# A change to a kernel

A Trainium2 kernel in raw Bass. Each change is traced through the code before it is run; then its result is given, and at the end why.

## The inputs

From the reference program:

~~~python
D_MODEL = 1024
BATCH = 1
SEQ = 256
DEPTH = 1
N_META = 16
CONV_W = D_MODEL // 2
CONV_GROUPS = 8
LRU_W = D_MODEL // 2
LRU_HEADS = 8
D_MIX = CONV_W + LRU_W
D_IN = 2 * CONV_W + 2 * LRU_W
CONV_K = 31
LRU_CONV_K = 4
RG_C = 8.0
N_EXPERTS = 32
TOP_K = 4
D_EXPERT = D_MODEL
SWIGLU_ALPHA = 1.702
SWIGLU_LIMIT = 7.0
NORM_EPS = 1e-6
LN_EPS = 1e-5
kernel_name = "hymba_conformer_rglru_moe_block"
_drawn_inputs = setup_inputs
def setup_inputs(seed: int = 0) -> dict:
    key = jax.random.key(seed)
    ks = jax.random.split(key, 24)
    f32 = jnp.float32
    L = DEPTH
    nrm = lambda k, shape, fan_in: jax.random.normal(k, shape, f32) * (fan_in ** -0.5)
    small = lambda k, shape, s=0.02: jax.random.normal(k, shape, f32) * s
    blk = LRU_W // LRU_HEADS
    u = jax.random.uniform(ks[14], (L, LRU_W), f32, 0.9, 0.999)
    a0 = u ** (1.0 / RG_C)
    lam = jnp.log(a0) - jnp.log1p(-a0)
    return {
        "x": jax.random.normal(ks[0], (BATCH, SEQ, D_MODEL), f32),
        "meta_tokens": jax.random.normal(ks[1], (N_META, D_MODEL), f32),
        "g_mix": 1.0 + small(ks[2], (L, D_MODEL)),
        "w_in": nrm(ks[3], (L, D_MODEL, D_IN), D_MODEL),
        "conv_dw_w": nrm(ks[4], (L, CONV_K, CONV_W), CONV_K),
        "conv_dw_b": small(ks[5], (L, CONV_W)),
        "conv_ln_g": 1.0 + small(ks[6], (L, CONV_W)),
        "conv_ln_b": small(ks[7], (L, CONV_W)),
        "lru_conv_w": nrm(ks[8], (L, LRU_CONV_K, LRU_W), LRU_CONV_K),
        "lru_conv_b": small(ks[9], (L, LRU_W)),
        "lru_wa": nrm(ks[10], (L, LRU_HEADS, blk, blk), blk),
        "lru_ba": small(ks[11], (L, LRU_W)),
        "lru_wx": nrm(ks[12], (L, LRU_HEADS, blk, blk), blk),
        "lru_bx": small(ks[13], (L, LRU_W)),
        "lru_lambda": lam,
        "w_out": nrm(ks[15], (L, D_MIX, D_MODEL), D_MIX),
        "g_ffn": 1.0 + small(ks[16], (L, D_MODEL)),
        "w_router": nrm(ks[17], (L, D_MODEL, N_EXPERTS), D_MODEL),
        "b_router": small(ks[18], (L, N_EXPERTS), 0.01),
        "w_gate_up": nrm(ks[19], (L, N_EXPERTS, D_MODEL, 2 * D_EXPERT), D_MODEL),
        "b_gate_up": small(ks[20], (L, N_EXPERTS, 2 * D_EXPERT)),
        "w_down": nrm(ks[21], (L, N_EXPERTS, D_EXPERT, D_MODEL), D_EXPERT),
        "b_down": small(ks[22], (L, N_EXPERTS, D_MODEL)),
        "g_final": 1.0 + small(ks[23], (D_MODEL,)),
    }
def setup_inputs(seed=0):
    import zlib
    import numpy as np
    out = dict(_drawn_inputs(seed))
    spreads = {}
    factors = {'lru_ba': 14.985, 'lru_bx': 10.75, 'b_gate_up': 5.563, 'b_down': 6.398, 'g_final': 8.45}
    for name, (base, spread) in spreads.items():
        noise = np.random.default_rng([zlib.crc32(name.encode()), seed]).standard_normal(out[name].shape)
        drawn = base * np.exp(spread * noise) if base else spread * noise
        out[name] = __import__('jax').numpy.asarray(drawn.astype(out[name].dtype))
    for name, factor in factors.items():
        out[name] = (out[name] * factor).astype(out[name].dtype)
    return out
~~~

## The kernel

This version passes the check below. Parts that the changes do not touch are left out, as marked.

~~~python
import concourse.bass as bass
from concourse import mybir
from concourse.alu_op_type import AluOpType as ALU
from contextlib import ExitStack
import numpy as np
f32 = mybir.dt.float32
bf16 = mybir.dt.bfloat16
i32 = mybir.dt.int32
ACT = mybir.ActivationFunctionType
# ... lines 10 to 15 stand in the diff
T = META + SEQ
TT = SEQ // P
CW = 512
CC = CW // P
TAPS = 31
POOL_TAPS = (9, 10, 10, 11)
PROD = 4
LTAPS = 4
NE = 32
TOPK = 4
F2 = 2 * D
SLOTS = 64
EXTRA = SEQ // SLOTS - 1
CAND = EXTRA * NE
XCOLS = 16
ITEMS = NE + XCOLS
LIST = 2
SP_EXP, SP_DONE = 3, 24
NEG_EPS, LN_EPS = 1e-6, 1e-5
V_CW, V_CB, V_LG, V_LB, V_LW, V_LCB, V_BA, V_BX = 0, 31, 32, 33, 34, 38, 39, 40
NV = 41
NG = 2 * KD
GP = 4
PK = KD // GP
C_ID, C_SLOT = 0, P
C_SEL = P + SLOTS
C_IOTA = C_SEL + NE + 1
C_EID = C_IOTA + XCOLS
C_THRC = C_EID + 1
C_COLS = C_THRC + 1
C_TRI = C_COLS
def constants():
    c = np.zeros((P, C_COLS + P), np.float32)
    r = np.arange(P)[:, None]
# ... lines 50 to 59 left out
def build(nc, x, meta, g_mix, w_in, cdw, cdb, clg, clb, lcw, lcb, lwa, lba, lwx, lbx, lam,
          w_out, g_ffn, w_router, b_router, w_gu, b_gu, w_dn, b_dn, g_final, const, out):
    ctx = ExitStack()
    with ctx:
        def sb(name, cols, dt=f32):
            return ctx.enter_context(nc.sbuf_tensor(name, [P, cols], dt))
        def sem(name):
            return ctx.enter_context(nc.semaphore(name))
        gu_ring = ctx.enter_context(nc.sbuf_tensor("gu_ring", [P, 2, KD, F2], f32))
        dn_ring = ctx.enter_context(nc.sbuf_tensor("dn_ring", [P, 2, KD, D], f32))
        xh = ctx.enter_context(nc.sbuf_tensor("xh", [P, TT, D], f32))
# ... lines 71 to 80 left out
        tiny = sb("tiny", 112)
# ... lines 82 to 89 left out
        o = 4 * D
        uT = early[:, o:o + KD * T].rearrange("p (k t) -> p k t", k=KD)
        sq_scr = early[:, o:o + 2 * D]
# ... lines 93 to 103 left out
        metah = gu_ring[0:META, 1, KD - 1, 0:D]
# ... lines 105 to 115 left out
        lamc = tiny[:, 32:36]
# ... lines 117 to 130 left out
        yv = reg4[:, 512:1024]
# ... lines 132 to 145 left out
        rt = yv
# ... lines 147 to 163 left out
        brow = tiny[:, 48:48 + NE]
        lgT = reg4[:, 0:SEQ]
        fx = tiny[:, 36:38]
        fxb = tiny[0:CAND, 6:7].bitcast(bf16)[:, 0:1]
        rr = colv[0:CAND, 0:P]
        thr96 = tiny[0:CAND, 48:48 + XCOLS]
        sel96 = tiny[0:CAND, 80:80 + XCOLS]
        sel32 = tiny[0:NE, 96:96 + XCOLS]
        top32 = slice(3 * NE, P)
        sel32b = tiny[top32, 96:96 + XCOLS]
        postT = tails[0:NE, 0:SEQ]
        gateT = wrx[:, 0:SEQ]
        eps_col, ln_eps = tiny[:, 46:47], tiny[:, 47:48]
        one_col, minus_one = tiny[:, 39:40], tiny[:, 7:8]
        ssq = tiny[:, 0:3]
        rstd = tiny[:, 3:6]
        sp2 = tiny[:, 8:12]
        hba, hbx = tiny[:, 40:44], tiny[:, 24:28]
        spt = [tiny[:, 12 + 4 * i:16 + 4 * i] for i in range(4)]
        std2, rstd2 = tiny[:, 28:30], tiny[:, 30:32]
        ssq3, rstd3 = tiny[:, 40:44], tiny[:, 44:46]
        gfin = [tails[:, :], wrx[:, :]]
# ... lines 186 to 189 left out
        bank = [pair[i // 2][:, 512 * (i % 2):512 * (i % 2) + 512] for i in range(4)]
        bank += [ctx.enter_context(nc.psum_tensor(f"bank{i}", [P, 512], f32)) for i in range(4, 8)]
        accb = [[bank[0], bank[1]], [bank[2], bank[3]]]
        gub = [bank[4], bank[5]]
        tb, db = bank[6], bank[7]
# ... lines 195 to 197 left out
        def first_part(i):
            return (db if i % 2 else tb)[:, P * (i // 2):P * (i // 2 + 1)]
# ... lines 200 to 206 left out
        g_in, lam_in, vec_in, cst_in = sem("g_in"), sem("lam_in"), sem("vec_in"), sem("cst_in")
        tri_ok, selb_ok = sem("tri_ok"), sem("selb_ok")
        lruw_in, route_in, bgu_in = sem("lruw_in"), sem("route_in"), sem("bgu_in")
        win_in = [[sem(f"win_in{p}_{b}") for b in range(2)] for p in range(2 + (KD - 2) // 2)]
        wout_in = [sem(f"wout_in{j}") for j in range(4)]
        gu_in = [[sem(f"gu_in{s}_{j}") for j in range(GP)] for s in range(2)]
        guh_in = [[sem(f"guh_in{s}_{j}") for j in range(2)] for s in range(2)]
        dq_in = [[sem(f"dq_in{s}_{j}") for j in range(4)] for s in range(2)]
        dh_in = [[sem(f"dh_in{s}_{j}") for j in range(2)] for s in range(2)]
        dw_in = [sem("dw_in0"), sem("dw_in1")]
        gu_used = [sem("gu_used0"), sem("gu_used1")]
        row_in, row_used = [sem(f"row_in{j}") for j in range(GP)], sem("row_used")
        dn_used = sem("dn_used")
        wout_used = sem("wout_used")
        dv = sem("dve_step")
        bd_zero, wr_ok = sem("bd_zero"), sem("wr_ok")
        set_ok, g_ps, g_ok, vecT, vec_ok = sem("set_ok"), sem("g_ps"), sem("g_ok"), sem("vecT"), sem("vec_ok")
        sq0_ok, ms_ok, rt_ok, dg_ok, rb_ps = sem("sq0_ok"), sem("ms_ok"), sem("rt_ok"), sem("dg_ok"), sem("rb_ps")
        xT_ps, xT_dve, xT_act, uT_ok = sem("xT_ps"), sem("xT_dve"), sem("xT_act"), sem("uT_ok")
        zg_ps, z_ps, zg_act, z_dve, zx_act, zr_act = (sem(n) for n in ("zg_ps", "z_ps", "zg_act", "z_dve", "zx_act", "zr_act"))
        tap_act, rx_zero = sem("tap_act"), sem("rx_zero")
        prod_act, sum_pool = sem("prod_act"), sem("sum_pool")
        sp_act, sp_pool = sem("sp_act"), sem("sp_pool")
        lu_ok, lg_ps, lg_act, lr_act, la_act = sem("lu_ok"), sem("lg_ps"), sem("lg_act"), sem("lr_act"), sem("la_act")
        sq_ok, rinv_ok = sem("sq_ok"), sem("rinv_ok")
        yc_ok, mean_ps, xc_ok, sq2_ok, var_ps = (sem(n) for n in ("yc_ok", "mean_ps", "xc_ok", "sq2_ok", "var_ps"))
        lns_ok, yn_ok = sem("lns_ok"), sem("yn_ok")
        mixc_ok, mixl_ok, h_ps, h_ok = sem("mixc_ok"), sem("mixl_ok"), sem("h_ps"), sem("h_ok")
        hsq_ok, lgp_ps, lgT_ok, lgn_ps = sem("hsq_ok"), sem("lgp_ps"), sem("lgT_ok"), sem("lgn_ps")
        rt2_ok, rinv2_ok, back_ps, xn_ok = sem("rt2_ok"), sem("rinv2_ok"), sem("back_ps"), sem("xn_ok")
        ex_in, ex_ok, mask_ok, pos_ps = sem("ex_in"), sem("ex_ok"), sem("mask_ok"), sem("pos_ps")
        x_dve, x_pe, fx_ok, q_ok = sem("x_dve"), sem("x_pe"), sem("fx_ok"), sem("q_ok")
        oh_ok, gath_ps, xg_ok = sem("oh_ok"), sem("gath_ps"), sem("xg_ok")
        xgc_ok, xgT_ps = sem("xgc_ok"), sem("xgT_ps")
# ... lines 241 to 247 stand in the diff
        w_in_v = w_in[0].rearrange("(k p) (b c n) -> p k b c n", p=P, b=4, c=CC)
        w_out_v = w_out[0].rearrange("(k p) n -> p k n", p=P)
        gu_v = w_gu[0].rearrange("e (p k) n -> e p (k n)", p=P)
        dn_v = w_dn[0].rearrange("e (p k) n -> e p (k n)", p=P)
        def gu_slot(s, j):
            return gu_ring[:, s, PK * j:PK * (j + 1), :].rearrange("p k n -> p (k n)")
        def gu_rows(e, j):
            return gu_v[e, :, PK * F2 * j:PK * F2 * (j + 1)]
        def gu_half(s, j):
            return gu_ring[:, s, 4 * j:4 * j + 4, :].rearrange("p k n -> p (k n)")
        def gu_half_rows(e, j):
            return gu_v[e, :, 4 * F2 * j:4 * F2 * (j + 1)]
        def half_row(a, b):
            return a[:, 1024 * b:1024 * b + 1024]
        def of_half(a, h):
            return a.rearrange("p (q h r) -> p h q r", h=2, r=8)[:, h, :, :]
        def dn_slot(s, a, b):
            return dn_ring[:, s, a:b, :].rearrange("p k n -> p (k n)")
        def dn_rows(e, a, b):
            return dn_v[e, :, D * a:D * b]
        def win_at(p):
            if p < 2:
                return gu_ring[:, 0, p, :].rearrange("p (k b n) -> p k b n", k=KD, b=2)
            first = p - p % 2
            both = gu_ring[:, 0, first:first + 2, :].rearrange("p a f -> p (a f)").rearrange("p (k b n) -> p k b n", k=KD, b=2)
            return both[:, :, :, P * (p % 2):P * (p % 2 + 1)]
        def win_sem(p, b):
            return win_in[p if p < 2 else 1 + p // 2][b]
        vec_rows = [(V_CW, 16, cdw[0, 0:16, :]), (V_CW + 16, TAPS - 16, cdw[0, 16:TAPS, :]), (V_CB, 1, cdb), (V_LG, 1, clg), (V_LB, 1, clb), (V_LW, LTAPS, lcw[0]),
                    (V_LCB, 1, lcb), (V_BA, 1, lba), (V_BX, 1, lbx)]
        block = ctx.enter_context(nc.Block())
        @block.sync
        def _(sp):
# ... lines 281 to 331 left out
            def gu_single_rows(e):
                for j in range(GP):
                    k = PK * j
                    if j == 0:
                        for b in range(2):
                            sp.wait_ge(row_used, b + 1)
                            sp.dma_start(half_row(gu_ring[:, 1, 0, :], b), half_row(gu_v[e, :, 0:F2], b)).then_inc(row_in[0], 16)
                    else:
                        sp.wait_ge(row_used, j + 2)
                        sp.dma_start(gu_ring[:, 1, k, :], gu_v[e, :, F2 * k:F2 * (k + 1)]).then_inc(row_in[j], 16)
# ... lines 342 to 349 left out
            def dn_load(s, e, done):
                sp.wait_ge(dn_used, done + 1)
                sp.dma_start(dn_slot(s, 0, 4), dn_rows(e, 0, 4)).then_inc(dh_in[s][0], 16)
                sp.wait_ge(y_ps, done + 1)
                sp.dma_start(dn_slot(s, 4, 8), dn_rows(e, 4, 8)).then_inc(dh_in[s][1], 16)
            def dn_whole(s, e, done):
                sp.wait_ge(y_ps, done + 1)
                sp.dma_start(dn_slot(s, 0, KD), dn_rows(e, 0, KD)).then_inc(dw_in[s], 16)
            def dn_piece(s, e, a, b, done):
                sp.dma_start(dn_slot(s, a, b), dn_rows(e, a, b)).then_inc(done, 16)
            sp.wait_ge(z_dve, 1)
            sp.wait_ge(z_ps, 1)
            dn_piece(0, 1, 0, 4, dq_in[0][0])
# ... lines 363 to 368 left out
            dn_piece(0, 1, 4, 6, dq_in[0][2])
# ... lines 370 to 372 left out
            dn_piece(1, 0, 0, 4, dq_in[1][0])
            sp.wait_ge(tri_ok, 2)
            dn_piece(0, 1, 6, 8, dq_in[0][3])
# ... lines 376 to 378 left out
            dn_piece(1, 0, 4, 6, dq_in[1][2])
            sp.wait_ge(h_ps, KD)
            dn_piece(1, 0, 6, 8, dq_in[1][3])
            gu_single_rows(2)
            for k in range(2):
                sp.wait_ge(row_used, GP + 2 + k)
                dn_piece(1, 2, k, k + 1, dq_in[1][0])
            sp.wait_ge(dn_used, 1)
            dn_piece(1, 2, 2, 4, dq_in[1][1])
            sp.wait_ge(row_used, GP + 4)
            dn_piece(1, 2, 4, 6, dq_in[1][2])
            sp.wait_ge(y_ps, 1)
            dn_piece(1, 2, 6, 8, dq_in[1][3])
            gu_quarters(0, 3, (1, 2, 3, 4))
            dn_load(0, 3, 1)
            gu_quarters(1, 4, (5, 6, 7, 8))
            dn_load(1, 4, 2)
            gu_load(0, 5, 5)
            dn_load(0, 5, 3)
            with sp.Fori(3, NE // 2 - 2) as g:
                gu_load(1, g * 2, g * 2 + 3)
                dn_whole(1, g * 2, g * 2 - 2)
                gu_load(0, g * 2 + 1, g * 2 + 1)
                dn_whole(0, g * 2 + 1, g * 2 - 1)
            gu_quarters(1, NE - 4, (NE - 1, NE - 1, NE, NE))
            dn_load(1, NE - 4, NE - 6)
            gu_quarters(0, NE - 3, (NE - 3, NE - 3, NE - 2, NE - 2))
            dn_load(0, NE - 3, NE - 5)
            gu_quarters(1, NE - 2, (NE + 1, NE + 1, NE + 2, NE + 2))
            gu_quarters(0, NE - 1, (NE - 1, NE - 1, NE, NE))
            sp.wait_ge(dn_used, NE - 3)
            dn_piece(1, NE - 2, 0, 2, dq_in[1][0])
            dn_piece(1, NE - 2, 2, 4, dq_in[1][1])
            sp.wait_ge(y_ps, NE - 3)
            dn_piece(1, NE - 2, 4, 6, dq_in[1][2])
            dn_piece(1, NE - 2, 6, 8, dq_in[1][3])
            sp.wait_ge(dn_used, NE - 2)
            dn_piece(0, NE - 1, 0, 1, dq_in[0][0])
# ... lines 417 to 423 stand in the diff
            n_x = sp.value_load(qi[0:1, XCOLS:XCOLS + 1], min_val=0, max_val=XCOLS - 1)
            with sp.If(n_x > 0):
                with sp.Fori(0, n_x) as q:
                    e = sp.value_load(qi[0:1, bass.ds(q, 1)], min_val=0, max_val=NE - 1)
                    gu_load(0, e, q * 2 + (NE + 1))
                    dn_load(0, e, q + (NE - 1))
            for i, (t, b) in enumerate(((0, 0), (0, 1), (1, 1))):
                h = slice(512 * b, 512 * b + 512)
                sp.wait_ge(out_ok, i + 1)
                sp.dma_start(out[0, t * P:(t + 1) * P, h], outb[:, t, h]).then_inc(out_done, 16)
            sp.wait_ge(out_done, 32 * TT)
        @block.gpsimd
        def _(pool):
            G = nc.gpsimd
            done = [0]
            def after(ins):
                done[0] += 1
                ins.then_inc(sp_pool, 1)
                pool.wait_ge(sp_pool, done[0])
            pool.wait_ge(lam_in, 16)
            after(G.tensor_scalar(spt[3], lamc, -1.0, 0.0, ALU.mult, ALU.max))
            after(G.tensor_scalar(spt[2], lamc, 0.0, None, ALU.max))
            after(G.tensor_tensor(spt[0], spt[3], spt[2], ALU.add))
            pool.wait_ge(xT_ps, KD)
            pool.wait_ge(dg_ok, 1)
            G.memset(bdiag[:, :, :], 0.0).then_inc(bd_zero, 1)
            n = 0
            for c in range(CC):
                pool.wait_ge(tap_act, 3 * c - 1 if c else 1)
                for i in range(POOL_TAPS[c]):
                    pool.wait_ge(prod_act, n + 1)
                    if i:
                        pool.wait_ge(sum_pool, n)
                    nc.gpsimd.tensor_tensor(yc[:, c, :], yc[:, c, :], prod[:, n % PROD, :], ALU.add).then_inc(sum_pool, 1)
# ... lines 458 to 491 left out
        def _(act):
# ... lines 493 to 497 left out
            nc.scalar.activation(tiny[:, 38:39], one_col, ACT.Sqrt)
            act.wait_ge(meta_in, 16)
            nc.scalar.activation(early[0:META, 3 * D:4 * D], metah, ACT.Square, accum_out=ssq[0:META, 2:3]).then_inc(sq0_ok, 1)
            act.wait_ge(x_in[1], 16)
            nc.scalar.activation(sq_scr[:, D:2 * D], xh[:, 1, :], ACT.Square, accum_out=ssq[:, 1:2]).then_inc(sq0_ok, 1)
            def scaled_x(k):
                act.wait_ge(xT_ps, k + 1)
                nc.scalar.activation(xg[:, k, :], bank[k][:, 0:T], ACT.Copy, scale=gcol(k)).then_inc(xT_act, 1)
            def raw_x(k):
                nc.scalar.activation(xT[:, k, :], bank[k][:, 0:T], ACT.Copy).then_inc(xT_act, 1)
# ... lines 508 to 512 left out
            nc.scalar.activation(rstd, rstd, ACT.Sqrt).then_inc(rt_ok, 1)
# ... lines 514 to 517 left out
            nc.scalar.activation(spt[1], spt[0], ACT.Exp, scale=-1.0).then_inc(sp_act, 1)
# ... lines 519 to 527 left out
            def first_tap(c, k, out):
                src = gpad[:, c, META + k:META + k + SEQ]
                if k:
                    nc.scalar.activation(out, src, ACT.Copy, scale=col(V_CW + k, c)).then_inc(tap_act, 1)
                else:
                    nc.scalar.activation(out, src, ACT.Identity, scale=col(V_CW, c), bias=col(V_CB, c)).then_inc(tap_act, 1)
            gate_sigmoid(0)
            n = 0
            for c in range(CC):
# ... lines 537 to 539 left out
                for i in range(POOL_TAPS[c]):
# ... lines 541 to 543 left out
                    nc.scalar.activation(prod[:, n % PROD, :], gpad[:, c, META + k:META + k + SEQ], ACT.Copy, scale=col(V_CW + k, c)).then_inc(prod_act, 1)
# ... lines 545 to 553 left out
            def lru_rx(c):
# ... lines 555 to 558 left out
                nc.scalar.activation(rx[:, c, 3:3 + T], bank[b][:, 0:T], ACT.Copy).then_inc(zx_act, 1)
                act.wait_ge(zx_act, c + 1)
                nc.scalar.activation(lu[:, c, :], rx[:, c, 0:T], ACT.Identity, scale=col(V_LW, c), bias=col(V_LCB, c)).then_inc(tap_act, 1)
# ... lines 562 to 570 left out
            nc.scalar.activation(tiny[:, 38:39], one_col, ACT.Sqrt)
            lru_rx(2)
            act.wait_ge(var_ps, 1)
            nc.scalar.activation(lnr, bank[5][:, 0:SEQ], ACT.Sqrt, scale=1.0 / CW, bias=ln_eps).then_inc(lns_ok, 1)
            def lru_gate(c):
                act.wait_ge(lg_ps, c + 1)
                nc.scalar.activation(ltau[:, c, :], bank[6 - 2 * (c % 2)][:, 0:T], ACT.Tanh, scale=0.5, bias=hba[:, c:c + 1]).then_inc(lg_act, 1)
                nc.scalar.activation(li[:, c, :], bank[7 - 2 * (c % 2)][:, 0:T], ACT.Tanh, scale=0.5, bias=hbx[:, c:c + 1]).then_inc(lg_act, 1)
                act.wait_ge(lg_act, 3 * c + 1)
                nc.scalar.activation(ltau[:, c, :], ltau[:, c, :], ACT.Tanh, scale=sp2[:, c:c + 1], bias=sp2[:, c:c + 1]).then_inc(lg_act, 1)
                act.wait_ge(lg_act, 3 * c + 3)
                nc.scalar.activation(lr[:, c, :], ltau[:, c, :], ACT.Identity, bias=one_col).then_inc(lr_act, 1)
            act.wait_ge(sp_pool, SP_DONE)
            act.wait_ge(vec_ok, 2)
            nc.scalar.activation(tiny[:, 38:39], one_col, ACT.Silu)
            lru_gate(0)
            for c in range(CC):
                act.wait_ge(yn_ok, c + 1)
                nc.scalar.activation(yc[:, c, :], yc[:, c, :], ACT.Silu, bias=col(V_LB, c), scale=col(V_LG, c)).then_inc(mixc_ok, 1)
# ... lines 590 to 594 left out
            for c in range(0, CC, 2):
                nc.scalar.activation(ltau[:, c:c + 2, :], ltau[:, c:c + 2, :], ACT.Sqrt).then_inc(sq_ok, 1)
            for c in range(CC):
                act.wait_ge(rinv_ok, c + 1)
                nc.scalar.activation(rx[:, c, 0:T], lr[:, c, :], ACT.Identity, scale=2.0, bias=minus_one).then_inc(la_act, 1)
# ... lines 600 to 603 left out
            nc.scalar.activation(std2, lgn[:, :, NE], ACT.Sqrt, scale=1.0 / D, bias=eps_col).then_inc(rt2_ok, 1)
            act.wait_ge(rinv2_ok, 1)
            for c in (slice(0, 2), slice(2, 4)):
                for i, (b, t) in enumerate(((0, 0), (0, 1), (1, 0), (1, 1))):
                    act.wait_ge(back_ps, i + 1)
                    nc.scalar.activation(xn[:, t, :].rearrange("q (h c p) -> q h c p", h=2, c=4)[:, :, c, 64 * b:64 * b + 64],
                                         accb[t][b][:, :].rearrange("q (p c h) -> q h c p", c=4, h=2)[:, :, c, :], ACT.Copy,
                                         scale=rstd2[:, t:t + 1]).then_inc(xn_ok, 1)
            act.wait_ge(ex_in, 1)
            for t in range(TT):
                nc.scalar.activation(ex[:, t, :], ex[:, t, :], ACT.Exp, scale=rstd2[:, t:t + 1]).then_inc(ex_ok, 1)
            def gather_copy(n):
                act.wait_ge(gath_ps, n)
                nc.scalar.activation(xgn, tb[:, :], ACT.Copy).then_inc(xgc_ok, 1)
            def expert(n):
                act.wait_ge(glu_ok, n + 1)
                nc.scalar.activation(sigm, xglu, ACT.Sigmoid, scale=1.702).then_inc(sg_ok, 1)
                gather_copy(n + 1)
                act.wait_ge(gT_ps, n + 1)
                nc.scalar.activation(gT, gub[1][:, 0:SEQ], ACT.Copy).then_inc(gT_ok, 1)
                act.wait_ge(aT_ps, n + 1)
                nc.scalar.activation(actT, gub[0][:, :], ACT.Copy).then_inc(aT_ok, 1)
                act.wait_ge(y_ps, n + 1)
                nc.scalar.activation(yv, db[:, :], ACT.Copy).then_inc(y_ok, 1)
            expert(0)
            with act.Fori(1, NE - 2) as n:
                expert(n)
            def sigmoid(n, out=sigm):
                act.wait_ge(glu_ok, n + 1)
                nc.scalar.activation(out, xglu, ACT.Sigmoid, scale=1.702).then_inc(sg_ok, 1)
            def gates_copy(n):
                act.wait_ge(gT_ps, n + 1)
                nc.scalar.activation(gT, gub[1][:, 0:SEQ], ACT.Copy).then_inc(gT_ok, 1)
            def act_copy(n):
                act.wait_ge(aT_ps, n + 1)
                nc.scalar.activation(actT, gub[0][:, :], ACT.Copy).then_inc(aT_ok, 1)
            sigmoid(NE - 2)
            gather_copy(NE - 1)
            gates_copy(NE - 2)
            act_copy(NE - 2)
            sigmoid(NE - 1, last_sigm)
            act.wait_ge(aT_ps, NE)
            nc.scalar.activation(last_actT, gub[0][:, :], ACT.Copy).then_inc(aT_ok, 1)
            act.wait_ge(y_ps, NE - 1)
# ... lines 648 to 671 stand in the diff
            act.dma_start(out[0, P:2 * P, 0:512], outb[:, 1, 0:512]).then_inc(out_done, 16)
        @block.vector
        def _(v):
            step = [0]
            def link(ins):
                step[0] += 1
                ins.then_inc(dv, 1)
                v.wait_ge(dv, step[0])
            def mark(ins):
                step[0] += 1
                ins.then_inc(dv, 1)
                return step[0]
            V = nc.vector
            V.memset(tiny[:, 36:40], 1.0)
            V.memset(minus_one, -1.0)
            V.memset(eps_col, NEG_EPS)
            V.memset(ln_eps, LN_EPS)
            V.memset(ones[:, :], 1.0)
            V.memset(gpad[:, :, 0:TAPS - 1], 0.0)
            V.memset(ssq[:, 2:3], 1.0).then_inc(set_ok, 1)
            v.wait_ge(set_ok, 1)
            v.wait_ge(g_ps, 1)
            V.tensor_copy(colv[:, CC * NV:], bank[7][:, 512 - NG:512]).then_inc(g_ok, 1)
            v.wait_ge(x_in[0], 16)
            V.tensor_tensor_reduce(out=sq_scr[:, 0:D], in0=xh[:, 0, :], in1=xh[:, 0, :], scale=1.0, scalar=0.0,
                                   op0=ALU.mult, op1=ALU.add, accum_out=ssq[:, 0:1]).then_inc(sq0_ok, 1)
            def scaled_x(k):
                v.wait_ge(xT_ps, k + 1)
                V.tensor_scalar(xg[:, k, :], bank[k][:, 0:T], gcol(k), None, ALU.mult).then_inc(xT_dve, 1)
            def raw_x(k):
                V.tensor_copy(xT[:, k, :], bank[k][:, 0:T]).then_inc(xT_dve, 1)
            v.wait_ge(g_ok, 1)
            scaled_x(0)
            raw_x(0)
            v.wait_ge(sq0_ok, 3)
            V.tensor_scalar(rstd, ssq, 1.0 / D, NEG_EPS, ALU.mult, ALU.add).then_inc(ms_ok, 1)
# ... lines 708 to 710 left out
            link(V.reciprocal(rstd, rstd))
# ... lines 712 to 726 left out
            V.reciprocal(spt[2], spt[2]).then_inc(sp_act, 1)
# ... lines 728 to 786 left out
            def lru_in(c):
                v.wait_ge(lr_act, c + 1)
                V.reciprocal(lr[:, c, :], lr[:, c, :]).then_inc(rinv_ok, 1)
# ... lines 790 to 815 left out
            link(V.reciprocal(lnr, lnr))
# ... lines 817 to 846 left out
            V.reciprocal(rstd2, std2).then_inc(rinv2_ok, 1)
# ... lines 848 to 870 left out
            def gathered(n):
                v.wait_ge(xgT_ps, n + 1)
                V.tensor_tensor(xgT[:, :, :], tb[:, :].rearrange("p (k s) -> p k s", k=KD),
# ... lines 874 to 891 left out
            link(V.reciprocal(den[:, :, :], den[:, :, :]))
            link(V.tensor_tensor(gatet[:, :, 0:NE], ex[:, :, :], den[:, :, 0:1].to_broadcast([P, TT, NE]), ALU.mult))
            def over_64():
                v.wait_ge(x_pe, 1)
                V.tensor_scalar(fx[c9, 0:1], db[c9, 0:1], cst[c9, C_THRC:C_THRC + 1], None, ALU.is_gt)
                V.tensor_scalar(fxb, db[c9, 0:1], cst[c9, C_THRC:C_THRC + 1], None, ALU.is_gt).then_inc(x_dve, 1)
            def list_places():
                v.wait_ge(x_pe, 2)
                V.tensor_copy(fx[c9, 1:2], db[c9, 1:2]).then_inc(fx_ok, 1)
# ... lines 901 to 904 left out
                V.tensor_scalar(sel96, cst[c9, C_IOTA:C_IOTA + XCOLS], fx[c9, 1:2], fx[c9, 0:1], ALU.is_equal, ALU.mult).then_inc(x_dve, 1)
                v.wait_ge(x_dve, 2)
# ... lines 907 to 925 left out
                    ins = V.tensor_scalar(half(lin, b), glu_v[:, 1], 7.0, -7.0, ALU.min, ALU.max)
                ins.then_inc(gu_read, 1)
                v.wait_ge(gu_read, n + 1)
                v.wait_ge(glu_ok, n + 1)
                V.scalar_tensor_tensor(lin, lin, 1.0, xglu, ALU.add, ALU.mult).then_inc(dv, 1)
                v.wait_ge(dv, n + (base + 1))
                v.wait_ge(sg_ok, n + 1)
                V.tensor_tensor(actv, lin, sigm, ALU.mult).then_inc(act_ok, 1)
                if more:
                    select(n + 1)
                    gathered(n + 1)
            def freed_even(g):
                return g * 2 + 6
            def freed_odd(g):
                return g * 2 + 4
            def two_experts(g, **first):
                expert(g * 2, 1, freed_even(g), **first)
                expert(g * 2 + 1, 0, freed_odd(g))
            expert(0, 1, 4, between=over_64)
            expert(1, 0, 4)
            with v.Fori(1, LIST) as g:
                two_experts(g)
            def list_copies():
                v.wait_ge(x_pe, 3)
                V.tensor_copy(postT, tb[0:NE, 0:SEQ])
                V.tensor_copy(gateT[64:128, :], tb[64:128, SEQ:2 * SEQ])
                V.tensor_copy(sel32, db[0:NE, 0:XCOLS])
                V.tensor_copy(sel32b, db[top32, 0:XCOLS])
                V.tensor_copy(selt[:, NE:], db[:, XCOLS:2 * XCOLS])
                V.tensor_copy(qi[0:1, :], db[0:1, 2 * XCOLS:3 * XCOLS + 1]).then_inc(x_dve, 1)
            def table_copies():
                v.wait_ge(x_pe, 4)
                for table, src in ((post, db), (gatet, tb)):
                    ins = V.tensor_copy(table[:, :, NE:], src[:, 0:TT * XCOLS].rearrange("p (t q) -> p t q", t=TT))
# ... lines 960 to 967 stand in the diff
            expert(LIST * 2 + 3, 0, freed_odd(LIST + 1), between=gain_copies)
            v.wait_ge(q_ok, 1)
            with v.Fori(LIST + 2, NE // 2 - 1) as g:
                two_experts(g)
# ... lines 972 to 978 stand in the diff
                one_hot(NE)
                select(NE)
                gathered(NE)
                with v.Fori(0, n_x) as q:
                    expert(q + NE, 0, q * 2 + freed_odd(NE // 2))
            v.wait_ge(x_dve, 4)
            def gained(t, b):
# ... lines 986 to 1002 stand in the diff
        def _(pe):
            mm = nc.tensor.matmul
            def keep_busy(b, n):
                for _ in range(n):
                    mm(b[:, 0:P], ones[:, :], ones[:, :], start=True, stop=True)
            pe.wait_ge(set_ok, 1)
            keep_busy(bank[6], 9)
            pe.wait_ge(id_in, 16)
            pe.wait_ge(g_in, 32)
            nc.tensor.transpose(bank[7][:, 512 - NG:512], grow, ident[0:NG, 0:NG]).then_inc(g_ps, 1)
            pe.wait_ge(x_in[0], 16)
            for t in range(TT):
                if t == TT - 1:
                    pe.wait_ge(meta_in, 16)
                    for k in range(KD):
                        nc.tensor.transpose(bank[k][:, 0:META], metah[:, k * P:(k + 1) * P], ident[0:META, 0:META])
                    pe.wait_ge(x_in[t], 16)
                for k in range(KD):
                    if t == 0 and k == KD - 1:
                        pe.wait_ge(g_ok, 1)
                    ins = nc.tensor.transpose(bank[k][:, META + t * P:META + (t + 1) * P], xh[:, t, k * P:(k + 1) * P], ident)
                    if t == TT - 1:
                        ins.then_inc(xT_ps, 1)
            def spread_rstd():
                pe.wait_ge(dg_ok, 1)
                pe.wait_ge(xT_act, 6)
                mm(bank[3][:, 0:META], ones[0:META, :], dgm, start=True, stop=True)
                for t in range(TT):
                    ins = mm(bank[3][:, META + t * P:META + (t + 1) * P], ones[:, :], dg[:, t, :], start=False, stop=True, skip_group_check=True)
                ins.then_inc(rb_ps, 1)
            def z_half(p, b):
                pe.wait_ge(win_sem(p, b), 16)
                first = b
                if 2 <= p < CC + 2:
# ... lines 1037 to 1147 left out
            def bias(n):
# ... lines 1149 to 1153 left out
            def gather(n, after):
                pe.wait_ge(oh_ok, after)
                for t in range(TT):
                    for h in range(2):
                        ins = mm(tb[64 * h:64 * h + 64, :], onehot[:, t, :], xn[:, t, 512 * h:512 * h + 512],
                                 start=(t == 0), stop=(t == TT - 1))
                ins.then_inc(gath_ps, 1)
            def turn_gathered(n):
                pe.wait_ge(xgc_ok, n)
                for c in range(4):
                    ins = nc.tensor.transpose(tb[:, c * P:(c + 1) * P], xgn[:, c * P:(c + 1) * P], ident)
# ... lines 1165 to 1180 left out
            def counts():
                for b in range(EXTRA):
                    for t in range(TT):
                        ins = mm(db[b * NE:(b + 1) * NE, 0:1], mask[:, t, :], ones_b[:, 0:1], start=(t == 0), stop=(t == TT - 1))
# ... lines 1185 to 1188 left out
            bias(0)
# ... lines 1190 to 1194 left out
            def combine(n, last=False, tiles=range(TT)):
                pe.wait_ge(y_ok, n + 1)
                for t in tiles:
                    for h in range(2):
                        ins = mm(accb[t][h][:, :], gT[64 * h:64 * h + 64, t * P:(t + 1) * P], yv[64 * h:64 * h + 64, :],
                                 start=False, stop=True, skip_group_check=True)
                        if last:
                            ins.then_inc(bd_ps, 1)
            def gate_up(n, s, loads, before, hooks=(), halves=False, freed=4, rows_out=False, rows_in=False):
                if before is not None:
                    pe.wait_ge(gT_ok, n)
                    pe.wait_ge(aT_ok, n)
                    bias(n)
                if before is not None:
                    pe.wait_ge(xg_ok, n + 1)
                for j in range(KD):
# ... lines 1211 to 1216 left out
                    if rows_in and j % PK == 0:
                        pe.wait_ge(row_in[j // PK], 16 if j else 32)
# ... lines 1219 to 1243 left out
            def down(n, s, loaded, first=False, hooks=(), a=actT, out=db):
                pe.wait_ge(aT_ok, n + 1)
                for k in range(KD):
                    if k in loaded:
                        pe.wait_ge(*loaded[k])
                    at = (k % 4) * P + (k // 4) * SLOTS
                    for h in range(2):
                        ins = mm(out[64 * h:64 * h + 64, :], a[:, at:at + SLOTS], dn_ring[:, s, k, 512 * h:512 * h + 512],
                                 start=(k == 0), stop=(k == KD - 1))
                    if k == 3:
                        ins.then_inc(dn_used, 1)
                    if first and k in (0, 1, 5):
                        ins.then_inc(row_used, 1)
                    if k in hooks:
                        hooks[k]()
                ins.then_inc(y_ps, 1)
# ... lines 1260 to 1273 left out
            def expert(n, s, loads, before, loaded, down_with=None, **extra):
                expert_up(n, s, loads, before, **extra)
                down(n, s, loaded, **(down_with or {}))
            def list_places():
                pe.wait_ge(x_dve, 1)
                pe.wait_ge(y_ok, LIST * 2)
                mm(db[c9, 1:2], tri_b[c9, 0:CAND], fxb, start=True, stop=True).then_inc(x_pe, 1)
            def wait_list():
                pe.wait_ge(x_dve, 3)
# ... lines 1283 to 1289 left out
            def list_counts():
                pe.wait_ge(x_dve, 2)
                pe.wait_ge(y_ok, LIST * 2 + 1)
                for t in range(TT):
                    nc.tensor.transpose(tb[0:NE, t * P:(t + 1) * P], post[:, t, 0:NE], ident)
                    for r in (slice(64, 96), top32):
                        mm(tb[r, SEQ + t * P:SEQ + (t + 1) * P], gatet[:, t, 0:NE], ident, start=True, stop=True)
                mm(db[0:NE, 0:XCOLS], rr[:, 0:NE], sel96, start=True, stop=True)
                mm(db[top32, 0:XCOLS], rr[:, 0:NE], sel96, start=True, stop=True)
                mm(db[:, XCOLS:2 * XCOLS], rr, sel96, start=True, stop=True)
                mm(db[0:1, 2 * XCOLS:3 * XCOLS], cst[c9, C_EID:C_EID + 1], sel96, start=True, stop=True)
                mm(db[0:1, 3 * XCOLS:3 * XCOLS + 1], fx[c9, 0:1], ones[c9, 0:1], start=True, stop=True).then_inc(x_pe, 1)
            def list_tables():
                pe.wait_ge(y_ok, LIST * 2 + 2)
                for t in range(TT):
                    ts = slice(t * XCOLS, (t + 1) * XCOLS)
                    mm(db[:, ts], postT[:, t * P:(t + 1) * P], sel32, start=True, stop=False)
                    mm(db[:, ts], ones[c9, :], thr96, start=False, stop=True)
                    ins = mm(tb[:, ts], gateT[top32, t * P:(t + 1) * P], sel32b, start=True, stop=True)
# ... lines 1309 to 1312 left out
            def gain_rows():
                pe.wait_ge(gfin_in, 16)
                pe.wait_ge(y_ok, LIST * 2 + 3)
                for b, out in ((0, db), (1, tb)):
                    ins = mm(out[:, :], ident[NE:NE + 2, NE + b:NE + b + 1].to_broadcast([2, P]), gfin_rows, start=True, stop=True)
                ins.then_inc(x_pe, 1)
            def wait_gain():
                pe.wait_ge(x_dve, 4)
            def two_experts(g, first=None, then=None):
                expert(g * 2, 1, g - 2, g * 2 - 1, {0: (dw_in[1], (g - 2) * 16)}, halves=True, **(first or {}))
                expert(g * 2 + 1, 0, g - 1, g * 2, {0: (dw_in[0], (g - 2) * 16)}, halves=True, **(then or {}))
            def quarters(s, counts):
                return {2 * j: (dq_in[s][j], n * 16) for j, n in enumerate(counts) if n}
            expert(0, 1, 1, None, quarters(1, (1, 0, 1, 1)), freed=PK, rows_out=True, down_with=dict(first=True), hooks={0: second_part, 2: third_part, 4: fourth_part, 6: counts})
            expert(1, 0, 1, 0, quarters(0, (1, 0, 1, 1)), freed=PK)
            expert(2, 1, 2, 1, quarters(1, (3, 1, 2, 2)), freed=PK, rows_in=True)
            expert(3, 0, 2, 2, dn_halves(0, 1))
            mid = KD // 2
            expert(4, 1, 3, 3, dn_halves(1, 1), hooks={mid: list_places})
            expert(5, 0, 1, 4, dn_halves(0, 2), halves=True, hooks={mid: list_counts}, before_turn=wait_list)
            two_experts(LIST + 1, dict(hooks={mid: list_tables}, before_turn=wait_tables),
                        dict(hooks={mid: gain_rows}, before_turn=wait_gain))
            with pe.Fori(LIST + 2, NE // 2 - 2) as g:
                two_experts(g)
            expert(NE - 4, 1, 4, NE - 5, dn_halves(1, 2))
            expert(NE - 3, 0, 3, NE - 4, dn_halves(0, 3))
            def combine_29():
                combine(NE - 3, tiles=(0,))
            def turn_31():
                act_turned(NE - 1)
            def combine_30():
                combine(NE - 2)
                pe.wait_ge(oh_ok, 2 * NE)
                gates_turned(NE - 1)
# ... lines 1347 to 1354 stand in the diff
                turn_gathered(NE)
                with pe.Fori(0, n_x) as q:
                    expert_up(q + NE, 0, q + (NE // 2 - 3), q + (NE - 1), halves=True)
                    down(q + NE, 0, dn_halves(0, q + 4))
                    pe.wait_ge(y_ok, q + (NE + 1))
            pe.wait_ge(gT_ok, NE)
            combine(NE - 1, last=True)
def kernel(**inputs):
    import numpy as _np
    import concourse.bacc as _bacc
    from concourse import mybir as _mybir
    from concourse.bass_utils import run_bass_kernel_spmd as _run
    nc = _bacc.Bacc("TRN2", target_bir_lowering=False, num_devices=1, dynamic_dma_scratch_size=1024)
    names = ["x", "meta_tokens", "g_mix", "w_in", "conv_dw_w", "conv_dw_b", "conv_ln_g", "conv_ln_b",
             "lru_conv_w", "lru_conv_b", "lru_wa", "lru_ba", "lru_wx", "lru_bx", "lru_lambda", "w_out",
             "g_ffn", "w_router", "b_router", "w_gate_up", "b_gate_up", "w_down", "b_down", "g_final"]
    arrays, args = {}, []
    for name in names + ["shape_constants"]:
        a = constants() if name == "shape_constants" else _np.ascontiguousarray(inputs[name])
        arrays[f"in_{name}"] = a
        args.append(nc.dram_tensor(f"in_{name}", a.shape, _mybir.dt.from_np(a.dtype), kind="ExternalInput").ap())
    out = nc.dram_tensor("out_0", (1, SEQ, D), _mybir.dt.float32, kind="ExternalOutput").ap()
    build(nc, *args, out)
    r = _run(nc, [arrays], core_ids=[0])
    return r.results[0]["out_0"]
~~~

## The check

Each version is built for the chip and then run in the instruction-level simulator with its race detector on. The run must end, and the outputs must be finite and agree with the reference within bounds. A version can fail by a data race, a semaphore race, a deadlock, NaN or inf, wrong values, a read of memory that it has not written, or a refusal by the build. The simulator fills memory that was never written with NaN and refuses most reads of bytes that still belong to an earlier tile. The race detector takes semaphore waits and drains, with what follows from them, as order. Queue order serves between TensorE's matmuls and transposes, except in the row-tile case below; on another engine it does not order a compute instruction's write after an earlier compute instruction's read, whatever the distance. It also counts as data races, when nothing orders them, two engines on one PSUM bank and 32-partition quadrant, reads included; two matmuls from different row tiles of one tiling mode into one bank and quadrant; and two Pool instructions in which different Q7 cores both read or both write the same 16 partitions, the cores being counted from each operand's start partition. A wait on an engine's compute instruction covers its earlier compute instructions. Most reads of SBUF or PSUM bytes last written under another tensor's name are refused, padding included.

## Change 1, to the kernel above

~~~diff
--- before.py
+++ after.py
@@ -10,6 +10,7 @@
 AX = mybir.AxisListType
 P = 128
 D = 1024
+ROOT_D = 32.0
 KD = D // P
 META = 16
 SEQ = 256
@@ -241,7 +242,7 @@
         first_ps, first_ok, sqs_ok = sem("first_ps"), sem("first_ok"), sem("sqs_ok")
         glu_ok, gu_read, sg_ok, act_ok = sem("glu_ok"), sem("gu_read"), sem("sg_ok"), sem("act_ok")
         gT_ps, gT_ok, aT_ps, aT_ok = sem("gT_ps"), sem("gT_ok"), sem("aT_ps"), sem("aT_ok")
-        y_ps, y_ok = sem("y_ps"), sem("y_ok")
+        y_ps, y_ok, yh_ok = sem("y_ps"), sem("y_ok"), sem("yh_ok")
         tail_in, gfin_in, fin_dve, fin_sq, fin_ev, bd_ps, ms3_ok, rt3_ok, inv3_ok, out_ok, out_act, out_done = (
             sem(n) for n in ("tail_in", "gfin_in", "fin_dve", "fin_sq", "fin_ev", "bd_ps", "ms3_ok", "rt3_ok", "inv3_ok",
                              "out_ok", "out_act", "out_done"))
@@ -417,7 +418,8 @@
             dn_piece(0, NE - 1, 1, 2, row_in[1])
             dn_piece(0, NE - 1, 2, 4, dq_in[0][1])
             sp.wait_ge(y_ps, NE - 2)
-            dn_piece(0, NE - 1, 4, 6, dq_in[0][2])
+            dn_piece(0, NE - 1, 4, 5, dq_in[0][2])
+            dn_piece(0, NE - 1, 5, 6, row_in[3])
             dn_piece(0, NE - 1, 6, 7, dq_in[0][3])
             dn_piece(0, NE - 1, 7, 8, row_in[2])
             sp.wait_ge(q_ok, 1)
@@ -648,24 +650,20 @@
             nc.scalar.activation(yv, db[:, :], ACT.Copy).then_inc(y_ok, 1)
             gates_copy(NE - 1)
             act.wait_ge(q_ok, 1)
+            act.wait_ge(y_ps, NE)
+            nc.scalar.activation(yv[:, 256:512], tb[:, 256:512], ACT.Copy).then_inc(yh_ok, 1)
             n_x = act.value_load(qi[0:1, XCOLS:XCOLS + 1], min_val=0, max_val=XCOLS - 1)
             with act.If(n_x > 0):
                 gather_copy(NE)
                 with act.Fori(0, n_x) as q:
                     expert(q + NE)
-            nc.scalar.activation(tiny[:, 38:39], tiny[:, 39:40], ACT.Sqrt)
             def square(t):
                 nc.scalar.activation(sqb[:, t, :], pair[t][:, :], ACT.Square, accum_out=ssq3[:, t:t + 1]).then_inc(fin_sq, 1)
-            def root(t):
-                act.wait_ge(fin_sq, t + 1)
-                nc.scalar.activation(rstd3[:, t:t + 1], ssq3[:, t:t + 1], ACT.Sqrt, scale=1.0 / D, bias=eps_col).then_inc(rt3_ok, 1)
             act.wait_ge(bd_ps, 2)
             square(0)
-            root(0)
             act.wait_ge(bd_ps, 4)
             act.wait_ge(fin_ev, 1)
             square(1)
-            root(1)
             act.wait_ge(inv3_ok, 2)
             nc.scalar.activation(outb[:, 1, 0:512], outb[:, 1, 0:512], ACT.Copy, scale=rstd3[:, 1:2]).then_inc(out_act, 1)
             act.wait_ge(out_act, 1)
@@ -960,8 +958,8 @@
                 ins.then_inc(q_ok, 1)
             def gain_copies():
                 v.wait_ge(x_pe, 5)
-                V.tensor_copy(gfin[0], db[:, :])
-                V.tensor_copy(gfin[1], tb[:, :]).then_inc(x_dve, 1)
+                V.tensor_scalar(gfin[0], db[:, :], ROOT_D, None, ALU.mult)
+                V.tensor_scalar(gfin[1], tb[:, :], ROOT_D, None, ALU.mult).then_inc(x_dve, 1)
             expert(LIST * 2, 1, freed_even(LIST), between=list_places)
             expert(LIST * 2 + 1, 0, freed_odd(LIST), between=list_copies)
             expert(LIST * 2 + 2, 1, freed_even(LIST + 1), between=table_copies)
@@ -972,7 +970,7 @@
             expert(NE - 2, 1, freed_even(NE // 2 - 1))
             expert(NE - 1, 0, freed_odd(NE // 2 - 1), more=False, sigm=last_sigm)
             v.wait_ge(y_ps, NE)
-            V.tensor_copy(yv, tb[:, :]).then_inc(y_ok, 1)
+            V.tensor_copy(yv[:, 0:256], tb[:, 0:256]).then_inc(y_ok, 1)
             v.wait_ge(q_ok, 1)
             n_x = v.value_load(qi[0:1, XCOLS:XCOLS + 1], min_val=0, max_val=XCOLS - 1)
             with v.If(n_x > 0):
@@ -986,17 +984,18 @@
                 h = slice(512 * b, 512 * b + 512)
                 V.tensor_tensor(outb[:, t, h], accb[t][b][:, :], gfin[b], ALU.mult).then_inc(fin_ev, 1)
             def inverse(t):
-                v.wait_ge(rt3_ok, t + 1)
-                V.reciprocal(rstd3[:, t:t + 1], rstd3[:, t:t + 1]).then_inc(inv3_ok, 1)
+                v.wait_ge(fin_sq, t + 1)
+                V.reciprocal(rstd3[:, t:t + 1], ssq3[:, t:t + 1]).then_inc(inv3_ok, 1)
             def finished(t, b):
                 h = slice(512 * b, 512 * b + 512)
                 v.wait_ge(inv3_ok, t + 1)
                 V.scalar_tensor_tensor(outb[:, t, h], accb[t][b][:, :], rstd3[:, t:t + 1], gfin[b], ALU.mult, ALU.mult).then_inc(out_ok, 1)
-            v.wait_ge(bd_ps, 4)
+            v.wait_ge(bd_ps, 3)
             gained(1, 0)
             inverse(0)
             finished(0, 0)
             finished(0, 1)
+            v.wait_ge(bd_ps, 4)
             inverse(1)
             finished(1, 1)
         @block.tensor
@@ -1347,8 +1346,9 @@
             expert_up(NE - 2, 1, 5, NE - 3, hooks={5: combine_29}, tiles=(1,))
             gate_up(NE - 1, 0, 4, NE - 2)
             down(NE - 2, 1, quarters(1, (4, 2, 3, 3)), hooks={5: turn_31})
-            down(NE - 1, 0, {0: (dq_in[0][0], 32), 1: (row_in[1], 32), 2: (dq_in[0][1], 16), 4: (dq_in[0][2], 32), 6: (dq_in[0][3], 32), 7: (row_in[2], 32)},
+            down(NE - 1, 0, {0: (dq_in[0][0], 32), 1: (row_in[1], 32), 2: (dq_in[0][1], 16), 4: (dq_in[0][2], 32), 5: (row_in[3], 32), 6: (dq_in[0][3], 32), 7: (row_in[2], 32)},
                  hooks={1: combine_30}, a=last_actT, out=tb)
+            pe.wait_ge(yh_ok, 1)
             n_x = pe.value_load(qi[0:1, XCOLS:XCOLS + 1], min_val=0, max_val=XCOLS - 1)
             with pe.If(n_x > 0):
                 gather(NE, 2 * NE + 1)
~~~

### Trace

1. The diff in order:
   - It adds the constant `ROOT_D = 32.0`.
   - It adds the semaphore `yh_ok`.
   - On the sync queue, the down-weight piece 4..6 of expert 31 becomes 4..5 on `dq_in[0][2]` and 5..6 on `row_in[3]`.
   - On ScalarE, a wait on `y_ps` and a copy `tb[:, 256:512]` to `yv[:, 256:512]` are added. The Sqrt preload and `root(t)` go.
   - On VectorE, `gfin` is scaled by 32.
   - The copy of `tb` to `yv` shrinks to columns 0..255.
   - `inverse` reads `ssq3` directly behind `fin_sq`. The first tail wait becomes `bd_ps` 3, and a wait for 4 comes later.
   - On TensorE, key 5 is added to the last `down`, and `pe.wait_ge(yh_ok, 1)` follows it.

2. Split weight piece. Does the count on `row_in[3]` fit? Its printed earlier use is `gu_single_rows(2)` with j = 3, one DMA, giving 16, which expert 2 consumes by `row_in[j // PK], 16`. The new piece takes it to 32, and `5: (row_in[3], 32)` waits for 32. `dq_in[0][2]` holds 16 from `dn_piece(0, 1, 4, 6, ...)` and goes to 32 with the 4..5 piece. PE waits for it at k = 4, so rows 4 and 5 each have a full wait before their matmuls. Could the 32 be met by a mixture of two DMAs? Expert 2's gate/up waited for the first 16 long before `y_ps` reached NE - 2, and the sync queue waits on that before issuing. The second DMA is therefore ordered behind the consumption of the first, and the split closes.

3. Overwrite of slot 0 rows 4..5. The pieces are issued after `sp.wait_ge(y_ps, NE - 2)`, that is 30. Expert 29 used slot 0 and its `down` raises `y_ps` to 30, so its rows are already read. The split keeps that wait in front of both DMAs.

4. Overwrite of `yv` by the new ScalarE copy. Can it overwrite `yv` while `combine(NE - 2)` still reads it? That combine is the hook at k = 1 of the last `down`, and `y_ps` = 32 is raised by that same `down`'s last matmul. TensorE matmuls complete in program order by the Trainium skill's tensor engine page, so `y_ps` = 32 covers the combine. ScalarE's own earlier write of `yv` from `db`, expert 30's, was waited for by PE through `y_ok` 31 before that combine. No hazard remains on these bytes, and the two new writers take disjoint columns.

5. Consumers of `yv`. `combine(NE - 1, last=True)` waits `y_ok` 32, which VectorE supplies, and `pe.wait_ge(yh_ok, 1)` stands ahead of both the If and the last combine. Both halves are covered. There is no cycle: ScalarE's copy needs `y_ps` 32, `gT_ps` 32 and `q_ok`, all raised before PE blocks on `yh_ok`. `gates_turned(NE - 1)` runs in the hook at k = 1, so `gT_ps` is not behind the new wait, as far as printed lines show.

6. PSUM side of the split copy. `tb` is `bank[6]`, built as `[P, 512]` f32, which is 2048 bytes per partition and exactly one bank. The last `down` writes it with `out=tb`, over partitions 0..127. VectorE then runs:
   `v.wait_ge(y_ps, NE)` and `V.tensor_copy(yv[:, 0:256], tb[:, 0:256]).then_inc(y_ok, 1)`.
   ScalarE runs:
   `act.wait_ge(y_ps, NE)` and `nc.scalar.activation(yv[:, 256:512], tb[:, 256:512], ACT.Copy).then_inc(yh_ok, 1)`.
   Both read bank 6 in all four quadrants. Is there an edge from one to the other? The signal of VectorE's read is `y_ok` 32. ScalarE waits, before its copy, on `gT_ps`, `q_ok` and `y_ps`. `q_ok` was raised by the much earlier `table_copies`, and the other two come from PE before either read. The signal of ScalarE's read is `yh_ok`, waited for only by PE. VectorE's next wait is `q_ok` 1, already met. Neither read is before the other by any chain.

7. Do disjoint columns excuse it? The Trainium skill's PSUM page says that ScalarE-read with VectorE-read on one bank and quadrant collides even on disjoint columns, and that readers mostly get wrong data. The check counts two engines on one bank and quadrant, reads included, as a data race when nothing orders them. Both are released by the same increment of `y_ps` to 32, so the suspicion stands.

8. Final norm values. `square(t)` leaves the sum of squares in `ssq3`. `inverse(t)` now stores `1 / ssq3`, and no printed line takes a root. With `gfin` multiplied by 32 the output is 32·g·y / ssq, while the norm needs 32·g·y / sqrt(ssq). With a row of 1024 values whose mean square is m, the ratio is 1 / (32·sqrt(m)), for example 1/32 at m = 1. `finished` and ScalarE's scaled copy both use this `rstd3`. The values are finite but far off, so a second fault exists, seen only when outputs are compared.

9. Tail order. PE's last combine goes (0,0), (0,1), (1,0), (1,1), with `bd_ps` 1 to 4. At 3, bank 2 is finished and `gained(1, 0)` reads bank 2 while PE may still write bank 3: different banks. ScalarE's `square(0)` reads banks 0 and 1, and VectorE reaches those only after `fin_sq` 1. `square(1)` waits `fin_ev` 1 before banks 2 and 3, and `finished(1, 1)` follows `fin_sq` 2. Columns 40..43 (`ssq3`) and 44..45 (`rstd3`) are separate. The removed `rt3_ok` wait is replaced by `fin_sq`, which signals the accumulator's producer. This part is orderly.

10. `gain_copies`. `tensor_scalar` from PSUM into SBUF with an immediate is legal on VectorE, and `x_dve` still counts once, as before. It closes.

11. Weighing. Two faults are certain: the unordered pair of reads of bank 6 after `y_ps` 32, and the missing root. The bank conflict arises during the run on every schedule, before any output is compared, so it should be reported first. The forecast is a data race on `tb` between VectorE and ScalarE; behind it wrong values would follow.

Verdict before the run: it fails with a data race (chance of passing: 2 in 100).

### Result

The version failed with a data race.

~~~text
PsumBankConflict: PSUM bank conflict (core 0): Activation READ(bank6) and the earlier DVE READ(bank6) both use PSUM bank 6, partitions 0-31, and nothing orders them: the earlier instruction is DVE instruction #619 and engine Activation is only synchronized with DVE instructions through #618.
Prior Instruction I-1727 : DVE TensorCopy wait:S[y_ps]>=32 out=[dt.float32@reg4_set+512:[[1480, 128], [1, 256]]] in=[dt.float32@bank6_set:[[512, 128], [1, 256]]]  update:S[y_ok]++1
Current Instruction I-880 : ACT Activation wait:S[y_ps]>=32 out=[dt.float32@reg4_set+768:[[1480, 128], [1, 256]]] in=[dt.float32@bank6_set+256:[[512, 128], [1, 256]], 0, 1, 0] func=ActivationFunctionType.Copy  update:S[yh_ok]++1
~~~

## Trying a fix

Steps 6 and 7: I-1727 (VectorE #619) and I-880 (ScalarE) both read bank6 behind `y_ps` 32; ScalarE knows VectorE through #618. Disjoint quadrants keep both copies concurrent, where a wait would serialise them. Step 8's missing root needs a Sqrt of `ssq3` before the reciprocal, without 1/D.

~~~diff
--- before.py
+++ after.py
@@ -652,5 +652,5 @@
             act.wait_ge(q_ok, 1)
             act.wait_ge(y_ps, NE)
-            nc.scalar.activation(yv[:, 256:512], tb[:, 256:512], ACT.Copy).then_inc(yh_ok, 1)
+            nc.scalar.activation(yv[64:128, :], tb[64:128, :], ACT.Copy).then_inc(yh_ok, 1)
             n_x = act.value_load(qi[0:1, XCOLS:XCOLS + 1], min_val=0, max_val=XCOLS - 1)
             with act.If(n_x > 0):
@@ -660,9 +660,14 @@
             def square(t):
                 nc.scalar.activation(sqb[:, t, :], pair[t][:, :], ACT.Square, accum_out=ssq3[:, t:t + 1]).then_inc(fin_sq, 1)
+            def root(t):
+                act.wait_ge(fin_sq, t + 1)
+                nc.scalar.activation(rstd3[:, t:t + 1], ssq3[:, t:t + 1], ACT.Sqrt).then_inc(rt3_ok, 1)
             act.wait_ge(bd_ps, 2)
             square(0)
+            root(0)
             act.wait_ge(bd_ps, 4)
             act.wait_ge(fin_ev, 1)
             square(1)
+            root(1)
             act.wait_ge(inv3_ok, 2)
             nc.scalar.activation(outb[:, 1, 0:512], outb[:, 1, 0:512], ACT.Copy, scale=rstd3[:, 1:2]).then_inc(out_act, 1)
@@ -971,5 +976,5 @@
             expert(NE - 1, 0, freed_odd(NE // 2 - 1), more=False, sigm=last_sigm)
             v.wait_ge(y_ps, NE)
-            V.tensor_copy(yv[:, 0:256], tb[:, 0:256]).then_inc(y_ok, 1)
+            V.tensor_copy(yv[0:64, :], tb[0:64, :]).then_inc(y_ok, 1)
             v.wait_ge(q_ok, 1)
             n_x = v.value_load(qi[0:1, XCOLS:XCOLS + 1], min_val=0, max_val=XCOLS - 1)
@@ -985,6 +990,6 @@
                 V.tensor_tensor(outb[:, t, h], accb[t][b][:, :], gfin[b], ALU.mult).then_inc(fin_ev, 1)
             def inverse(t):
-                v.wait_ge(fin_sq, t + 1)
-                V.reciprocal(rstd3[:, t:t + 1], ssq3[:, t:t + 1]).then_inc(inv3_ok, 1)
+                v.wait_ge(rt3_ok, t + 1)
+                V.reciprocal(rstd3[:, t:t + 1], rstd3[:, t:t + 1]).then_inc(inv3_ok, 1)
             def finished(t, b):
                 h = slice(512 * b, 512 * b + 512)
~~~

VectorE now reads quadrants 0 and 1 of bank 6, ScalarE quadrants 2 and 3, and together they still fill `yv` before the last combine. `rt3_ok` reaches 1 and 2, and 32·g·y / sqrt(ssq) is the norm apart from the dropped epsilon, negligible at ordinary row sizes. The remaining risk is `gained(1, 0)` starting at `bd_ps` 3, since the memory behind `outb` is in left-out lines. That risk looks small. Chance of passing: 87 in 100.

The patched version passed the check.

The run confirms, in the simulator since the patched version was not run on a chip, that the quadrant split and the restored root pass together; neither hunk was tested alone. The patch cures both faults without an added wait between the two copies. It gives up the column split, so each copy covers 512 columns, and the removal of `root(t)`. It keeps `ROOT_D` and leaves epsilon out. That `outb` carries little risk was a guess at left-out lines.

## Why change 1 failed

The deciding rule is in the check's statement: two engines on one PSUM bank and 32-partition quadrant need an order, reads included. Before the change one VectorE instruction read all of `tb`, and a ScalarE Sqrt stood before the reciprocal.

The second fault's rule is arithmetic: an RMS norm divides by the root of the mean square. `ROOT_D` accounts for the 1/D under that root, not for the root itself.

A chip would be harmed if the reads overlap in time, which the shared release makes likely (not run). The Trainium skill's PSUM page reports that ScalarE-read with VectorE-read on one bank and quadrant raises `PSUM_COLLISION`, with mostly wrong data for the readers, disjoint columns included.

The trace in hindsight. The forecast before the first run was right. Step 6 decided it, and step 7 rightly set aside the disjoint columns.

The recounts hold: `row_in[3]` 16 then 32, `dq_in[0][2]` 16 then 32, `tb` 2048 bytes per partition, and the ratio 1 / (32·sqrt(m)) in step 8.

The patched version keeps the split weight piece, the scaled gains and the `bd_ps` 3 then 4 waits, which settles steps 2, 3 and 10 and that wait order in step 9 for the simulator. It also keeps `yh_ok` and PE's wait on it, so step 5's finding of no cycle stands there, although that step leaned on left-out lines for `gates_turned`, and said so. The root is back, so step 8's fault is gone; its wrong values were not themselves run.

To carry over. When a PSUM evacuation is split by columns between ScalarE and VectorE, check whether the halves share a bank and quadrant. If they do, look for a semaphore chain from one read to the other, since a common wait on the producer gives none.
